# A change to a kernel

A Trainium2 kernel in raw Bass. Each change is traced through the code before it is run; then its result is given, and at the end why.

## The inputs

From the reference program:

~~~python
D_MODEL = 1024
BATCH = 1
SEQ = 256
DEPTH = 2
DEC_BATCH = 8
DEC_SEQ = 1
PAST_LEN = 1024
PAGE_SIZE = 128
N_EVEN = (DEPTH + 1) // 2
N_ODD = DEPTH // 2
H_A = 8
HD_A = 64
GDN_CONV = 4
GDN_CHUNK = 64
H_B = 8
DK_B = 64
DV_B = 64
HGRN_CHUNK = 32
H_C = 8
HD_C = 64
MOBA_BLOCK = 256
MOBA_TOPK = 3
MOBA_QBLOCK = 64
N_BUCKETS = 32
MAX_DISTANCE = 128
S5_GROUPS = 32
S5_GROUP_CH = 16
S5_STATE = 64
N_MEM = 256
MEM_H = 4
MEM_HD = 128
D_FF = 2816
FFN_CONV = 3
EPS = 1e-6
EV_IN = 4 * H_A * HD_A + 2 * H_A + H_B * (2 * DK_B + 2 * DV_B)
OD_IN = 3 * H_C * HD_C + S5_GROUPS * S5_GROUP_CH
EV_OUT = H_A * HD_A + H_B * DV_B
OD_OUT = H_C * HD_C + S5_GROUPS * S5_GROUP_CH
kernel_name = 'hybrid_gdn_hgrn2_moba_s5_decoder_step'
~~~

The reference program's inputs, by name, type and shape:

~~~text
x_prompt: float32 [1, 256, 1024]
x_sample: float32 [8, 1, 1024]
state_gdn_conv: float32 [1, 8, 3, 1536]
state_gdn: float32 [1, 8, 8, 64, 64]
state_hgrn: float32 [1, 8, 8, 64, 64]
cache_moba_k: float32 [1, 80, 128, 8, 64]
cache_moba_v: float32 [1, 80, 128, 8, 64]
state_s5_re: float32 [1, 8, 32, 64]
state_s5_im: float32 [1, 8, 32, 64]
cache_mem_k: float32 [2, 8, 256, 4, 128]
cache_mem_v: float32 [2, 8, 256, 4, 128]
state_ffn_conv: float32 [2, 8, 2, 2816]
page_table: int32 [8, 8]
mem_prompt: float32 [1, 256, 1024]
rel_bias: float32 [32, 8]
hgrn_lb_raw: float32 [3, 512]
norm_mix: float32 [2, 1024]
norm_mem: float32 [2, 1024]
norm_memkv: float32 [2, 1024]
norm_ffn: float32 [2, 1024]
mem_wq: float32 [2, 1024, 512]
mem_wkv: float32 [2, 1024, 1024]
mem_gq: float32 [2, 128]
mem_gk: float32 [2, 128]
mem_wo: float32 [2, 512, 1024]
ffn_w_gu: float32 [2, 1024, 5632]
ffn_conv_w: float32 [2, 3, 2816]
ffn_conv_b: float32 [2, 2816]
ffn_w_down: float32 [2, 2816, 1024]
ev_w_in: float32 [1, 1024, 4112]
ev_w_out: float32 [1, 1024, 1024]
gdn_conv_w: float32 [1, 4, 1536]
gdn_A_log: float32 [1, 8]
gdn_dt_bias: float32 [1, 8]
gdn_norm: float32 [1, 64]
hgrn_norm: float32 [1, 64]
od_w_in: float32 [1, 1024, 2048]
od_w_out: float32 [1, 1024, 1024]
moba_gq: float32 [1, 64]
moba_gk: float32 [1, 64]
s5_A_re: float32 [1, 32, 64]
s5_A_im: float32 [1, 32, 64]
s5_log_dt: float32 [1, 32]
s5_B_re: float32 [1, 32, 64, 16]
s5_B_im: float32 [1, 32, 64, 16]
s5_C_re: float32 [1, 32, 16, 64]
s5_C_im: float32 [1, 32, 16, 64]
s5_D: float32 [1, 32, 16]
s5_glu_w: float32 [1, 512, 1024]
~~~

## The kernel

This version passes the check below. Parts that the changes do not touch are left out, as marked.

~~~python
import math
from contextlib import ExitStack
import numpy as np
import concourse.bass as bass
from concourse import mybir
F32 = mybir.dt.float32
I32 = mybir.dt.int32
R32 = mybir.dt.float32r
ALU = mybir.AluOpType
ACT = mybir.ActivationFunctionType
AX = mybir.AxisListType.X
D = 1024
KC = D // 128
L = 256
NS = 8
T = L + NS
H = 8
HC = 4
HD = 64
CHK = 128
NCH = L // CHK
# ... lines 22 to 24 left out
DFF = 2816
FT = DFF // 128
PAGES = 8
POOL_PAGES = 80
NT = 16
# ... lines 30 to 36 stand in the diff
TWO_PI = 2.0 * math.pi
MAGIC = 12582912.0
VEC = {}
_off = 0
for _name, _w in [("norm_mix", 16), ("norm_mem", 16), ("norm_memkv", 16), ("norm_ffn", 16), ("mem_gq", 2),
                  ("mem_gk", 2), ("ffn_w", 2 * 3 * FT), ("ffn_b", 2 * FT), ("conv_w", 48), ("gdn_norm", 1),
                  ("hgrn_norm", 1), ("moba_gq", 1), ("moba_gk", 1), ("lb", 12), ("s5_re", NT), ("s5_im", NT),
                  ("s5_dt", NT), ("s5_d", 4), ("small", 2), ("relb", H), ("relb0", 1), ("w_ab", KC * 40)]:
    VEC[_name] = _off
    _off += _w
# ... lines 47 to 53 stand in the diff
    _off += _w
CONW = _off
def constants():
    c = np.zeros((128, CONW), np.float32)
    p = np.arange(128)
    def put(name, a):
        c[:a.shape[0], CON[name]:CON[name] + a.shape[1]] = a
    put("ident", np.eye(128))
    put("ones", np.ones((128, 128)))
    put("bd", (p[:, None] // 64 == p[None] // 64) * 1.0)
    put("neg", np.where(p[None] >= p[:, None], 0.0, BIG))
# ... lines 65 to 72 stand in the diff
        c[h, at:at + 64] = 1.0
    def bucket(n):
        if n < 16:
            return n
        return min(16 + int(math.log(n / 16) / math.log(8.0) * 16 + 1e-9), 31)
    for j in range(512):
        dist = j - 255
        c[32 if dist < 0 else bucket(dist), CON["hotx"] + j] = 1.0
    for k in range(1024):
        c[bucket(1024 - k), CON["hots"] + k] = 1.0
    for q in range(H):
        for j in range(4):
            c[32 * j + q, CON["sel"] + 4 * q + j] = 1.0
    put("cmask", ((p[:, None] // HCK == p[None] // HCK) & (p[None] >= p[:, None])) * 1.0)
    return c
def make_plan():
    order, slots, slot_of = [], [], {}
# ... lines 90 to 99 left out
    def stream(name, i, cols, last):
        if last is None:
            used[0] += 1
            last = ("used", used[0])
# ... lines 104 to 136 left out
    def ffn(l):
        lin(f"gu{l}", 2 * FT, 2, 2048, after=lambda m: m or order.append(("ss", "ffn", l)))
        lin(f"down{l}", KC, 1, SLOTW)
    order.append(("ab",))
    order.append(("ss", "mix", 0))
    lin("ev_in_a", 4, 2, 2048)
    lin("ev_in_a", 8, 2, 2048, 4, lambda m: order.append(("hn", "l2", m - 4)))
    order.append(("gc",))
    lin("ev_in_a", 12, 2, 2048, 8, lambda m: order.append(("hn", "l2", m - 4)))
    lin("ev_in_a", 16, 2, 2048, 12, lambda m: order.extend([(n, m - 12) for n in ("bcB", "bcG", "bcL", "gr")]))
# ... lines 147 to 163 stand in the diff
        order.extend([("u", t), ("o", t, 0), ("o", t, 1), ("S", "gdn", t)])
    lin("ev_in_b", 4, 2, 2048)
    for i in range(HC):
        order.append(("su", "gdn", i))
# ... lines 168 to 171 left out
    for t in range(NCH):
        order.extend([("htk", t), ("htv", t)])
    for g in G4:
# ... lines 175 to 177 left out
    for g in G4:
# ... lines 179 to 185 left out
    order.append(("ss", "memkv", 0))
# ... lines 187 to 189 left out
    lin("od_in", 8, 2, 2048, after=lambda m: m or order.append(("ss", "mix", 1)))
# ... lines 191 to 226 left out
def build(nc, A):
    order, slots, slot_of = make_plan()
# ... lines 229 to 237 left out
    slot_value, seen = [], [0] * SLOTS
    for s, (kind, _, _, _, _) in enumerate(slots):
        seen[s % SLOTS] += 16 * (4 if kind == "page" else 1)
        slot_value.append(seen[s % SLOTS])
    with ExitStack() as ctx:
# ... lines 243 to 248 left out
        def sem(name):
            return ctx.enter_context(nc.semaphore(name))
        banks = [ctx.enter_context(nc.psum_tensor(f"bank{i}", [128, 512], F32)) for i in range(NBANK)]
        def bank(key):
            return banks[no[key] % NBANK]
        def blocks(key, n=4, p0=0, p1=128):
# ... lines 255 to 261 left out
        sq, sq_r = split_sb("sq", [128, KC, T])
        mix, mix_r = split_sb("mix", [128, KC, T])
# ... lines 264 to 266 left out
        rs = sb("rs", [128, T])
# ... lines 268 to 272 left out
        sg = sb("sg", [128, HC, HD])
        lbt = sb("lbt", [128, 8, HC])
        par = sb("s5par", [128, 24, NT])
# ... lines 276 to 279 left out
        gcol = sb("gcol", [128, NCH, H])
        WORK = 22600
        work, work_r = split_sb("work", [128, WORK])
        def place(at, *dims, of=None):
            n = int(np.prod(dims))
            assert at + n <= WORK, (at, n)
            v = (work if of is None else of)[:, at:at + n]
            if len(dims) == 2:
                v = v.rearrange("p (a b) -> p a b", a=dims[0])
            if len(dims) == 3:
                v = v.rearrange("p (a b c) -> p a b c", a=dims[0], b=dims[1])
            if len(dims) == 4:
                v = v.rearrange("p (a b c d) -> p a b c d", a=dims[0], b=dims[1], c=dims[2])
            return v, at + n
        def cst(name, w=128, i=0, p=128):
            return con[0:p, CON[name] + i * w:CON[name] + (i + 1) * w]
        def col(name, i=0, p0=0, p1=128):
            return vec[p0:p1, VEC[name] + i:VEC[name] + i + 1]
        def cols(name, n, i=0, p0=0, p1=128):
            return vec[p0:p1, VEC[name] + i:VEC[name] + i + n]
# ... lines 300 to 305 stand in the diff
        con2_in = sem("con2_in")
        (con_in, vec_in, x_in, pages_in, hist_in, memx_in, sgs_in, shs_in, fh_in, s5_in, bias_in) = [
            sem(n) for n in ("con_in", "vec_in", "x_in", "pages_in", "hist_in", "memx_in", "sgs_in", "shs_in",
                             "fh_in", "s5_in", "bias_in")]
        act_step, dve_step, pool_step = sem("act_step"), sem("dve_step"), sem("pool_step")
        msq_ready, pages_used = sem("msq_ready"), sem("pages_used")
        sq_ready, r_ready, h_ready = sem("sq_ready"), sem("r_ready"), sem("h_ready")
        dt_ready, gate_min, gate_written = sem("dt_ready"), sem("gate_min"), sem("gate_written")
        sum_ready, x2_in, h_normed, zg_ready = [sem(n) for n in ("sum_ready", "x2_in", "h_normed", "zg_ready")]
        hsq_ready, hr_ready, hn_done = sem("hsq_ready"), sem("hr_ready"), sem("hn_done")
# ... lines 316 to 322 stand in the diff
        smax_ready, p_exp, p_ready = [sem(n) for n in ("smax_ready", "p_exp", "p_ready")]
        mx_ready, pp_ready, sel_ready, qz_ready = [sem(n) for n in ("mx_ready", "pp_ready", "sel_ready", "qz_ready")]
        fpads, fconv_done, fsilu_done, fcopy_done = [
            sem(n) for n in ("fpads", "fconv_done", "fsilu_done", "fcopy_done")]
        wh_ready, wl_ready, xh_ready, xl_ready, ah_ready, al_ready, sq_used = [
            sem(n) for n in ("wh_ready", "wl_ready", "xh_ready", "xl_ready", "ah_ready", "al_ready", "sq_used")]
        bx_stored, qk_ready = sem("bx_stored"), sem("qk_ready")
        s5_par, s5_turned, s5_g, s5_end, s5_prod, s5_hs, s5_mats = [
            sem(n) for n in ("s5_par", "s5_turned", "s5_g", "s5_end", "s5_prod", "s5_hs", "s5_mats")]
        eps_ready, relb_ready, s5_gl2 = [sem(n) for n in ("eps_ready", "relb_ready", "s5_gl2")]
        hg_stored, mem_stored, ffn_stored, kv_stored = [
            sem(n) for n in ("hg_stored", "mem_stored", "ffn_stored", "kv_stored")]
        def full(eng, key):
            eng.wait_ge(psum_full, no[key] + 1)
        def drained(eng, key):
            eng.wait_ge(psum_free[no[key] % NBANK], no[key] // NBANK + 1)
        def drain(ins, key):
            return ins.then_inc(psum_free[no[key] % NBANK], 1)
# ... lines 341 to 347 left out
        norms = [k[1:] for k in order if k[0] == "ss"]
# ... lines 349 to 351 left out
        NORM_G = {"mix": "norm_mix", "memkv": "norm_memkv", "mem": "norm_mem", "ffn": "norm_ffn"}
        G4 = [(t, p) for t in range(NCH) for p in range(2)]
# ... lines 354 to 357 left out
        qkv, e = place(e, 12, T)
        kb, e = place(e, HC, T)
        bk, e = place(e, HC, T)
        qe, e = place(e, HC, T)
        vb, e = place(e, HC, T)
        ke, e = place(e, HC, L)
        ketok, e = place(e, NCH, 512)
        vbtok, e = place(e, NCH, 512)
# ... lines 366 to 385 stand in the diff
        zh, _ = place(BK, HC, T)
        zi, _ = place(QE, HC, T)
        zf, _ = place(KE, HC, T)
        zk, e = place(KE + 4 * T, HC, T)
        fl, e = place(e, HC, L // HCK)
        assert e <= QKD
        lf, _ = place(VB, HC, L)
        bcs, _ = place(2048, HC, L)
# ... lines 394 to 398 left out
        hws2, _ = place(3204, HC, NS, HD)
        hkt, e = place(e, NCH, 512)
        assert e <= KB
        SH = [place(QKD + 256 * (k % 8), HC, HD)[0] for k in range(8)]
        hvt, _ = place(XX, NCH, 512)
        hws1, _ = place(XX, HC, NS, HD)
        shs, _ = place(0, HC, NS, HD)
# ... lines 406 to 419 left out
        act_, _ = place(0, FT, T)
# ... lines 421 to 439 left out
        spt, _ = place(e - 1024, 4, 4, 4, H)
        ssc, e = place(e, 2, 1024)
        kz, _ = place(e - 1024, HC, NS, 32)
        tb5, _ = place(e - 1024, 2, NT, 32)
# ... lines 444 to 454 left out
        xs, e2 = place(s0, 2, 2, 2, LS)
        xt5, e2 = place(e2, 2, 2, 2, LS)
        ta, e2 = place(e2, 2, 2, 2, LS)
        tb, e2 = place(e2, 2, 2, LS)
        gg, e2 = place(e2, 2, 2, 2, LS)
        first, e2 = place(e2, 2, 2, 2, LS)
# ... lines 461 to 485 left out
        def _(sp):
# ... lines 487 to 491 left out
            for s, (kind, name, i, w, _) in s_slots:
# ... lines 493 to 503 left out
                if s >= SLOTS:
                    last = slots[s - SLOTS][4]
                    if last[0] == "used":
                        sp.wait_ge(pages_used, last[1])
                    else:
                        full(sp, last)
# ... lines 510 to 514 left out
                for j, page in enumerate(numbers):
                    sp.dma_start(dst[:, 512 * j:512 * (j + 1)].unsqueeze(1),
                                 pool[bass.ds(page, 1)].rearrange("a p n -> p a n")).then_inc(ring_full[s % SLOTS], 16)
        @block.gpsimd
        def _(pool):
# ... lines 520 to 529 left out
            pool.wait_ge(hist_in, 16)
            drained(pool, ("lin", "ev_in_a", 11))
            nc.gpsimd.tensor_copy(cvo[:, :, 0:3], zqkv[:, :, 256:259])
            nc.gpsimd.tensor_copy(cvo[:, :, 3:19], ch[:, :, 8:24])
            nc.gpsimd.tensor_copy(cvo[:, :, 19:27], zqkv[:, :, 259:267]).then_inc(cvo_ready, 1)
# ... lines 535 to 552 stand in the diff
            pool.wait_ge(sgs_in, 16)
            pool.wait_ge(w_ready, 1)
            nc.gpsimd.tensor_tensor(sgs, sgs, egc[:, :, 1:9].unsqueeze(3).broadcast_to([128, HC, NS, HD]),
                                    ALU.mult).then_inc(sdec_ready, 1)
            pool.wait_ge(sst_ready, 4)
# ... lines 558 to 571 left out
            nc.gpsimd.tensor_tensor(shs, shs, zf[:, :, L:T].unsqueeze(3).broadcast_to([128, HC, NS, HD]),
                                    ALU.mult).then_inc(sdec_ready, 1)
            full(pool, ("ho", G4[3]))
            drained(pool, ("lin", "ev_in_b", 11))
            nc.gpsimd.tensor_tensor(hws2, cst("i2", 64).unsqueeze(1).unsqueeze(1).broadcast_to([128, HC, NS, HD]),
                                    zi[:, :, L:T].unsqueeze(3).broadcast_to([128, HC, NS, HD]),
# ... lines 578 to 589 left out
            def ffn_rows(l):
# ... lines 591 to 594 left out
                for i in range(FT + 2):
# ... lines 596 to 599 left out
                    if i >= 2:
                        pool.wait_ge(ah_ready, l * FT + i - 1)
                        nc.gpsimd.tensor_tensor(act_lo[:, i - 2, :], act_[:, i - 2, :],
                                                act_hi[:, i - 2, :].bitcast(F32), ALU.subtract).then_inc(al_ready, 1)
# ... lines 604 to 634 left out
        def _(act):
# ... lines 636 to 647 left out
            def norm(i):
# ... lines 649 to 659 left out
                f(rs[:, 0:w], lnb[:, 0, 0:w], ACT.Exp, scale=-0.5).then_inc(r_ready, 1)
            seen = {"hn": 0, "norm": 0}
            def squares(name, chunks=range(KC)):
                for m in chunks:
                    drained(act, ("lin", name, m))
                    f(sq[:, m, :], x[:, m, :], ACT.Square).then_inc(sq_ready, 1)
# ... lines 666 to 702 left out
            def copy_out(key, dst, src):
                full(act, key)
                drain(f(dst, src, ACT.Copy), key)
# ... lines 706 to 744 left out
            for m in range(KC):
                if m == 4:
                    act.wait_ge(x2_in, 16)
                f(sq[:, m, :], x[:, m, :], ACT.Square).then_inc(sq_ready, 1)
# ... lines 749 to 760 left out
            def in_a(m):
# ... lines 762 to 764 left out
                if 2 <= m < 14:
                    act.wait_ge(conv_done, m - 1)
                    f(qkv[:, m - 2, :], qkv[:, m - 2, :], ACT.Silu).then_inc(silu_done, 1)
            def silued(i):
                act.wait_ge(silu_done, i + 1)
                return qkv[:, i, :]
            def between(i):
# ... lines 772 to 774 left out
                if i == 4:
                    copy_out(("gc",), gcol[:, :, :], bank(("gc",))[:, 0:NCH * H].rearrange("p (t h) -> p t h", t=NCH))
# ... lines 777 to 782 left out
            for gi in range(4):
                f(dt_[:, gi, :], dt_[:, gi, :], ACT.Exp).then_inc(dt_ready, 1)
            act.wait_ge(lb_step, 1)
            f(lbt[:, 0:3, :], lbt[:, 0:3, :], ACT.Exp).then_inc(lb_step, 1)
            for t in range(NCH):
# ... lines 788 to 797 stand in the diff
                        blocks(key, 4, 64 * p, 64 * p + 64), ACT.Copy), key)
            def so_copy(name):
                copy_out(("sO", name), oT[:, :, L:T], bank(("sO", name))[:, 0:32].rearrange("p (c s) -> p c s", c=HC))
            for t in range(NCH):
                copy_out(("u", t), utok, bank(("u", t))[:, :])
# ... lines 803 to 896 left out
            def ffn(l):
# ... lines 898 to 911 left out
                for m in range(KC):
# ... lines 913 to 916 left out
                    if l == 0 and m == 1:
                        f(par[:, 0, :], cols("s5_dt", NT), ACT.Exp).then_inc(s5_par, 1)
                    if l == 0 and m == 3:
# ... lines 920 to 922 left out
                        f(par[:, 5, :], par[:, 5, :], ACT.Sin).then_inc(s5_par, 1)
# ... lines 924 to 999 left out
        def _(pe):
            at = [0]
            def begin(key):
                assert order[at[0]] == key, (order[at[0]], key)
                if at[0] >= NBANK:
                    pe.wait_ge(psum_free[at[0] % NBANK], at[0] // NBANK)
                return bank(key)
            def end(ins):
                ins.then_inc(psum_full, 1)
                at[0] += 1
            def mm(out, lhsT, rhs, start=True, stop=True):
                return nc.tensor.matmul(out, lhsT, rhs, start=start, stop=stop, skip_group_check=True)
# ... lines 1012 to 1023 left out
            def open_(key):
                assert at[0] <= no[key] < at[0] + NBANK
                if no[key] >= NBANK:
                    pe.wait_ge(psum_free[no[key] % NBANK], no[key] // NBANK)
                return bank(key)
            def close(ins, key):
                assert order[at[0]] == key
                end(ins)
# ... lines 1032 to 1035 left out
            def slot_done(ins, name, i):
                last = slots[slot_of[(name, i)]][4]
# ... lines 1038 to 1072 left out
            def transposes(key, srcs):
                b = begin(key)
                for j, v in enumerate(srcs):
                    ins = tr(b[:, 128 * j:128 * (j + 1)], v)
                end(ins)
# ... lines 1078 to 1111 left out
            def state_out(name, st, q, n):
                pe.wait_ge(sst_ready, 4 * n)
                b = begin(("sO", name))
                for c in range(HC):
                    for s in range(NS):
                        for p in range(2):
                            ps = slice(64 * p, 64 * p + 64)
# ... lines 1119 to 1128 left out
            def gate_columns():
                b = begin(("gc",))
                pe.wait_ge(gate_rows, 4)
                for t in range(NCH):
                    ins = mm(b[:, t * H:(t + 1) * H], gs[0:8, 4, t * 128:(t + 1) * 128], ident[0:8, 0:H])
                end(ins)
            def gate_rows_out(c):
# ... lines 1136 to 1139 left out
                for name, r, w in (("bcB", 0, T), ("bcG", 2, T), ("bcL", 3, L)):
                    b = begin((name, c))
                    end(mm(b[:, 0:w], cst("selc", i=c, p=8), gs[0:8, r, 0:w]))
                b = begin(("gr", c))
                for p in range(2):
                    ins = mm(b[:, p * L:(p + 1) * L], cst("selh", i=2 * c + p, p=8), gs[0:8, 4, 0:L])
                end(ins)
            for m in range(16):
                lin("ev_in_a", m, KC, 2, h, T)
                if 4 <= m < 12:
                    hn("l2", m - 4, T, bd)
                if m == 7:
                    gate_columns()
                if m >= 12:
                    gate_rows_out(m - 12)
            for t in range(NCH):
                drained(pe, ("bcL", HC - 1))
# ... lines 1157 to 1201 stand in the diff
                    drained(pe, ("S", "gdn", t - 1))
                    b = [open_(("ks", p)) for p in range(2)]
                    for c in range(HC):
                        for p in range(2):
                            ps = slice(64 * p, 64 * p + 64)
                            ins = mm(b[p][:, c * 64:(c + 1) * 64], bk[ps, c, ts], sg[ps, c, :])
                            if c == HC - 1:
                                close(ins, ("ks", p))
                    drained(pe, ("ks", 1))
# ... lines 1211 to 1217 stand in the diff
                pp = [(p, slice(64 * p, 64 * p + 64)) for p in range(2)]
                for c in range(HC):
                    cs = slice(c * 128, (c + 1) * 128)
                    if t:
                        for p, ps in pp:
                            mm(b[p][ps, cs], sg[ps, c, :], qe[ps, c, ts], True, False)
                    for p, ps in pp:
                        hh_ = 2 * c + p
                        ins = mm(b[p][ps, cs], utok[:, hh_ * 64:(hh_ + 1) * 64], blk(qkd, 2 * t + p, c), t == 0, True)
                        if c == HC - 1:
                            close(ins, ("o", t, p))
                b = begin(("S", "gdn", t))
                for hh_ in range(H):
                    ps, cs = slice(64 * (hh_ % 2), 64 * (hh_ % 2) + 64), slice(hh_ * 64, (hh_ + 1) * 64)
                    ins = mm(b[ps, (hh_ // 2) * 64:(hh_ // 2 + 1) * 64], ketok[:, t, cs], utok[:, cs])
                end(ins)
            pe.wait_ge(h_normed, 1)
            for m in range(4):
                lin("ev_in_b", m, KC, 2, h, T)
            state_update("gdn", ws2, 2)
            for m in range(4, 8):
                lin("ev_in_b", m, KC, 2, h, T)
            state_out("gdn", sgs, qkv, 1)
# ... lines 1241 to 1246 left out
            for t in range(NCH):
                ts = slice(t * 128, (t + 1) * 128)
# ... lines 1249 to 1251 left out
            for t in range(NCH):
                ts = slice(t * 128, (t + 1) * 128)
                b = [open_(("att", (t, p))) for p in range(2)]
                for c in range(HC):
                    for p in range(2):
                        ps = slice(64 * p, 64 * p + 64)
# ... lines 1258 to 1263 left out
            for k in range(L // HCK):
# ... lines 1265 to 1267 left out
                for hh_ in range(H):
                    ps, cs = slice(64 * (hh_ % 2), 64 * (hh_ % 2) + 64), slice(hh_ * 64, (hh_ + 1) * 64)
                    ins = mm(b[ps, (hh_ // 2) * 64:(hh_ // 2 + 1) * 64], hkt[rs_, t, cs], hvt[rs_, t, cs])
                end(ins)
            for t in range(NCH):
# ... lines 1273 to 1277 left out
                for c in range(HC):
                    for p, ps in pp:
                        hh_ = 2 * c + p
# ... lines 1281 to 1294 left out
            for m in range(KC):
                if m == 4:
                    norm(norms.index(("memkv", 0)))
                lin("ev_out", m, KC, 2, mix, T, lambda k: pe.wait_ge(mix_ready, k + 1))
            def memory(l):
# ... lines 1300 to 1359 left out
                for hh_ in range(MH):
                    drained(pe, ("O", f"mem{l}", hh_))
# ... lines 1362 to 1511 left out
            for p in range(2):
                ps = slice(64 * p, 64 * p + 64)
                for c in range(HC):
                    for g in range(2):
                        hh_ = 2 * c + p
# ... lines 1517 to 1536 left out
        def _(dve):
            step = Steps(dve, dve_step)
            V = nc.vector
            def tt(out, a, b, op):
                return V.tensor_tensor(out, a, b, op)
            def stt(out, a, s, b, op0, op1):
                return V.scalar_tensor_tensor(out, a, s, b, op0, op1)
# ... lines 1544 to 1578 left out
            def residual_split(name, l):
                for m in range(KC + 1):
                    if m < KC:
                        residual(name, (m,))
                    if m:
# ... lines 1584 to 1586 left out
                        stt(sq_lo[:, k, :], x[:, k, :], col("norm_ffn", KC * l + k), h_r[:, k, :].bitcast(F32),
                            ALU.mult, ALU.subtract).then_inc(xl_ready, 1)
            def headnorm(name, n, w, src, gain, dst, after=None):
                base = hn_no[(name, 0)]
                for i in (range(n) if isinstance(n, int) else n):
                    dve.wait_ge(hr_ready, base + i + 1)
                    stt(dst(i), src(i), gain(i), hr[:, (base + i) % 2, 0:w], ALU.mult, ALU.mult).then_inc(hn_done, 1)
# ... lines 1594 to 1596 left out
            def attend(name, n, hd, scale, after):
                pbuf, _ = att_buf[name]
                def scores(i):
# ... lines 1600 to 1608 left out
                    else:
                        bv = hank[:, i, 255:256]
                        bv = bass.AP(tensor=bv.tensor, offset=bv.offset, ap=[list(bv.ap[0]), [128, 2], [-1, L]])
                        drain(stt(v, sv, scale, bv, ALU.mult, ALU.add), key)
# ... lines 1613 to 1695 left out
            drain(tt(hr[32:40, 0, :], bank(("ab",))[32:40, 0:T], rs[32:40, :], ALU.mult), ("ab",))
# ... lines 1697 to 1700 left out
            def gate_decays():
# ... lines 1702 to 1704 left out
                for t in range(NCH):
                    ts = slice(t * 128, (t + 1) * 128)
                    step(V.tensor_tensor_scan(gs[0:8, 4, ts], cst("ones", p=8), gs[0:8, 1, ts], 0.0, ALU.mult, ALU.add))
# ... lines 1708 to 1719 left out
            for m in range(12):
                key = ("lin", "ev_in_a", m)
                full(dve, key)
                drain(tt(zqkv[:, m, 3:3 + T], bank(key)[:, 0:T], rs[:, :], ALU.mult), key)
# ... lines 1724 to 1740 left out
            for c in range(HC):
                key = ("lin", "ev_in_a", 12 + c)
                full(dve, key)
                drain(tt(zg[:, c, :], bank(key)[:, 0:T], rs[:, :], ALU.mult), key)
# ... lines 1745 to 1750 left out
                tt(vb[:, c, :], qkv[:, 8 + c, :], B, ALU.mult)
                drain(tt(kb[:, c, :], qkv[:, 4 + c, :], B, ALU.mult), ("bcB", c))
                drained(dve, ("bcB", c))
                tt(bk[:, c, :], kb[:, c, :], G, ALU.mult)
                tt(qe[:, c, :], qkv[:, c, :], G, ALU.mult)
                drain(V.tensor_copy(egc[:, c, :], G[:, L - 1:T]), ("bcG", c))
                drain(tt(ke[:, c, :], qkv[:, 4 + c, 0:L], E_, ALU.mult), ("bcL", c))
# ... lines 1758 to 1761 left out
                for gi, (t, p) in enumerate(G4):
                    ins = stt(dt_[:, gi, c * 128:(c + 1) * 128],
                              bank(("gr", c))[:, p * L + t * 128:p * L + (t + 1) * 128],
                              gcol[:, t, 2 * c + p:2 * c + p + 1], cst("neg"), ALU.subtract, ALU.add)
# ... lines 1766 to 1796 stand in the diff
            for p in range(2):
                full(dve, ("ks", p))
# ... lines 1799 to 1804 stand in the diff
                          ALU.mult, ALU.add)
            drain(ins, ("S", "gdn", 1))
            bc4 = lambda v: v.unsqueeze(3).broadcast_to([128, HC, NS, HD])
            bc3 = lambda v: v.unsqueeze(2).broadcast_to([128, NS, HD])
            def state_update(name, w1, st, k, n):
                for c in range(HC):
                    key = ("su", name, c)
                    full(dve, key)
                    drain(tt(w1[:, c], bank(key)[:, :].rearrange("p (s v) -> p s v", s=NS), bc3(k[:, c, L:T]),
# ... lines 1814 to 1821 left out
            step(tt(ws2, cst("i2", 64).unsqueeze(1).unsqueeze(1).broadcast_to([128, HC, NS, HD]),
                    bc4(vb[:, :, L:T]), ALU.mult))
            tt(ws2, ws2, ws1, ALU.subtract).then_inc(w_ready, 1)
            def gated(gate, at):
                def after(i):
                    tt(mix[:, at + i, :], tmp[:, i % 2, :], gate[:, i, :], ALU.mult).then_inc(mix_ready, 1)
# ... lines 1828 to 1841 left out
            tt(ch4(d1), b4, b4[:, :, mid:mid + 1].broadcast_to([128, 32, HCK]), ALU.subtract).then_inc(dec_ready, 1)
            tt(ch4(d2), b4[:, :, end_:end_ + 1].broadcast_to([128, 32, HCK]), b4, ALU.subtract).then_inc(dec_ready, 1)
# ... lines 1844 to 1853 left out
            for gi, g in enumerate(G4):
                full(dve, ("att", g))
                drain(V.copy_predicated(attb[:, gi, :].rearrange("p (n k) -> p n k", n=4),
# ... lines 1857 to 1887 left out
            def memory(l):
# ... lines 1889 to 1915 left out
                drain(V.tensor_copy(mix[:, 0:4, L:T], bank(("sx", name))[:, 0:32].rearrange("p (h s) -> p h s", h=MH)),
# ... lines 1917 to 1920 left out
            def weights_low(l, n):
# ... lines 1922 to 1925 left out
                tt(ring_r[:, s_ % SLOTS, 0:w], ring[:, s_ % SLOTS, 0:w], w_hi[:, k % 2, 0:w].bitcast(F32),
                   ALU.subtract).then_inc(wl_ready, 1)
            def ffn(l):
# ... lines 1929 to 1933 left out
                for i in range(FT + 1):
                    if 1 <= i < FT:
                        weights_low(l, i + 1)
                    if i < FT:
# ... lines 1938 to 1942 left out
                        drain(tt(g[:, 2:2 + T], bank(key)[:, 0:T], rs[:, :], ALU.mult), key)
# ... lines 1944 to 1980 left out
            dve.wait_ge(r_ready, norms.index(("mix", 1)) + 1)
            def od_in(m):
                key = ("lin", "od_in", m)
                full(dve, key)
                drain(tt(zo[:, m, :], bank(key)[:, 0:T], rs[:, :], ALU.mult), key)
            od_in(0)
            step(V.memset(relr, 0.0))
            V.tensor_copy(relr.rearrange("p (j h) -> p j h", j=4)[:, :, 0:H],
                          relb[0:32, :].unsqueeze(1).broadcast_to([32, 4, H])).then_inc(relb_ready, 1)
# ... lines 1990 to 2031 left out
            for c in range(HC):
                for p in range(2):
                    ps = slice(64 * p, 64 * p + 64)
# ... lines 2035 to 2066 left out
            def own_score():
                full(dve, ("self",))
                drain(V.tensor_scalar(gs2[:, 2, :], bank(("self",))[:, 0:2], HD ** -0.5, col("relb0"), ALU.mult, ALU.add),
                      ("self",))
            def score_rows(i):
# ... lines 2072 to 2086 left out
                drain(stt(dst, bank(key)[:, :], HD ** -0.5, bsp[:, half, :], ALU.mult, ALU.add), key)
# ... lines 2088 to 2146 left out
            def y_out(c):
# ... lines 2148 to 2152 left out
                drain(stt(tmpy[:, c, L:T], zo[:, 12 + c, L:T], col("s5_d", c), bank(key)[:, L:T], ALU.mult, ALU.add),
# ... lines 2154 to 2191 left out
            drain(tt(mix[:, 0:4, L:T], w, ob, ALU.add), ("sx", "moba"))
# ... lines 2193 to 2208 left out
            for c in range(HC):
# ... lines 2210 to 2212 left out
                drain(tt(mix[:, 4 + c, :], bank(key)[:, 0:T], tmp[:, c % 2, :], ALU.mult), key)
# ... lines 2214 to 2233 left out
    def put(name, v, at=0):
# ... lines 2235 to 2303 left out
def kernel(**inputs):
# ... lines 2305 to 2317 left out
    def rows(a):
# ... lines 2319 to 2335 left out
    return tuple(np.ascontiguousarray(a) for a in out)
~~~

## The check

Each version is built for the chip and then run in the instruction-level simulator with its race detector on. The run must end, and the outputs must be finite and agree with the reference within bounds. A version can fail by a data race, a semaphore race, a deadlock, NaN or inf, wrong values, a read of memory that it has not written, or a refusal by the build. The simulator fills memory that was never written with NaN and refuses most reads of bytes that still belong to an earlier tile.

## Change 1, to the kernel above

~~~diff
--- before.py
+++ after.py
@@ -30,7 +30,8 @@
 LS = L // 2
 EPS = 1e-6
 BIG = -1.0e30
-LEV = 7
+LEV = 6
+HB = CHK // 2
 SLOTS = 4
 SLOTW = FT * 128
 NBANK = 8
@@ -47,7 +48,8 @@
 VECW = _off
 CON = {}
 _off = 0
-for _name, _w in [("ident", 128), ("ones", 128), ("bd", 128), ("neg", 128), ("i2", 64), ("lev", LEV * 128),
+for _name, _w in [("ident", 128), ("ones", 128), ("bd", 128), ("neg", 128), ("i2", 64), ("lev", LEV * 64),
+                  ("levt", LEV * 64),
                   ("selh", H * 128), ("selc", HC * 128), ("hotx", 512), ("hots", 1024),
                   ("cmask", 128), ("sel", 4 * H)]:
     CON[_name] = _off
@@ -65,8 +67,11 @@
     put("i2", (p[:, None] % 64 == np.arange(64)[None]) * 1.0)
     for l in range(LEV):
         b = 1 << l
-        m = (p[None] // (2 * b) == p[:, None] // (2 * b)) & (p[None] // b % 2 == 1) & (p[:, None] // b % 2 == 0)
-        c[:, CON["lev"] + 128 * l:CON["lev"] + 128 * (l + 1)] = m
+        r, f = p[:, None] % 64, np.arange(64)[None]
+        m = (f // (2 * b) == r // (2 * b)) & (f // b % 2 == 1) & (r // b % 2 == 0)
+        mt_ = (f // (2 * b) == r // (2 * b)) & (r // b % 2 == 1) & (f // b % 2 == 0)
+        c[:, CON["lev"] + 64 * l:CON["lev"] + 64 * (l + 1)] = m
+        c[:, CON["levt"] + 64 * l:CON["levt"] + 64 * (l + 1)] = mt_
     for h in range(H):
         c[h, CON["selh"] + 128 * h:CON["selh"] + 128 * (h + 1)] = 1.0
         at = CON["selc"] + 64 * h
@@ -147,17 +152,20 @@
     for t in range(NCH):
         order.extend([("trk", t), ("trv", t)])
     G4 = [(t, par) for t in range(NCH) for par in range(2)]
-    for t in range(NCH):
-        order.extend([(n, (t, par)) for n in ("QK", "KK") for par in range(2)])
+    for g in G4:
+        order.append(("KK", g))
     for g in G4:
         order.append(("X1", g))
     for l in range(1, LEV):
         for g in G4:
             order.append(("T1", l, g))
         for g in G4:
-            order.append(("ZT", l, g))
-            if l < LEV - 1:
-                order.append(("Z", l, g))
+            order.append(("Z", l, g))
+        if l in (2, 3):
+            order.extend([("QK", (l - 2, par)) for par in range(2)])
+    for n in ("TL", "WL"):
+        for g in G4:
+            order.append((n, g))
     for t in range(NCH):
         if t:
             order.extend([("ks", 0), ("ks", 1)])
@@ -300,6 +308,13 @@
         ident, ones, bd = cst("ident"), cst("ones"), cst("bd")
         def four(ap):
             return ap.unsqueeze(1).broadcast_to([128, 4, 128])
+        def block_of(v, gi, row, column):
+            v = v[64 * row:64 * row + 64] if gi is None else v[64 * row:64 * row + 64, gi, :]
+            return v.rearrange("p (n k) -> p n k", n=4)[:, :, 64 * column:64 * column + 64]
+        def half_of(v, gi, row):
+            return v[64 * row:64 * row + 64, gi, :].rearrange("p (n k) -> p n k", n=4)
+        def four64(ap):
+            return ap.unsqueeze(1).broadcast_to([128, 4, 64])
         psum_full = sem("psum_full")
         psum_free = [sem(f"psum_free{i}") for i in range(NBANK)]
         ring_full = [sem(f"ring_full{i}") for i in range(SLOTS)]
@@ -316,7 +331,8 @@
         mix_ready, stored, sgs_out = sem("mix_ready"), sem("stored"), sem("sgs_out")
         pads_ready, lb_step, gate_rows, conv_done, silu_done = [
             sem(n) for n in ("pads_ready", "lb_step", "gate_rows", "conv_done", "silu_done")]
-        cvo_ready, xt_ready, ml_ready = [sem(n) for n in ("cvo_ready", "xt_ready", "ml_ready")]
+        cvo_ready, xt_ready, xt_clear, xt_wide = [
+            sem(n) for n in ("cvo_ready", "xt_ready", "xt_clear", "xt_wide")]
         w_ready, sdec_ready, sst_ready = sem("w_ready"), sem("sdec_ready"), sem("sst_ready")
         fk_ready, lf_ready, dec_ready, exp_ready, hg_dve, hg_pool, att_zero = [
             sem(n) for n in ("fk_ready", "lf_ready", "dec_ready", "exp_ready", "hg_dve", "hg_pool", "att_zero")]
@@ -366,20 +382,21 @@
         qkd, e = place(e, 4, 512)
         ws1, _ = place(e - 2048, HC, NS, HD)
         gs, _ = place(e, 5, T)
-        xx, e = place(e, 4, 512)
-        ws2, _ = place(e - 2048, HC, NS, HD)
+        xx, _ = place(e, 4, 256)
+        ws2, e = place(e, HC, NS, HD)
         dt_, e = place(e, 4, 512)
         rhst, e = place(e, 512)
         utok, e = place(e, 512)
         rmask, e = place(e, L)
         assert e <= WORK - HC * T
         zg, _ = place(WORK - HC * T, HC, T)
-        mt, _ = place(0, 4, 512)
-        ml, _ = place(2048, 2, 512)
+        mt, e2 = place(0, 4, 256)
+        moff, _ = place(e2, 4, 256)
         sgs, _ = place(0, HC, NS, HD)
         flat = "p a b -> p (a b)"
-        xt = sq[:, :, :].rearrange(flat)[:, 0:2048].rearrange("p (g n) -> p g n", g=4)
-        t1 = mix[:, :, :].rearrange(flat)[:, 0:2048].rearrange("p (g n) -> p g n", g=4)
+        xw = sq[:, :, :].rearrange(flat)[:, 0:2048].rearrange("p (g n) -> p g n", g=4)
+        t1, xt = [mix[:, :, :].rearrange(flat)[:, at:at + 1024].rearrange("p (g n) -> p g n", g=4)
+                  for at in (0, 1024)]
         KB, BK, QE, VB, KE, QKD, XX = [3204 + 12 * T + n for n in (0, 4 * T, 8 * T, 12 * T, 16 * T, 16 * T + 3072,
                                                                    16 * T + 5120)]
         zq, _ = place(KB, HC, T)
@@ -535,18 +552,16 @@
             pool.wait_ge(cvo_ready, 1)
             store(A["o_gconv"], cvo[:, :, :])
             pool.wait_ge(con2_in, 16)
-            for l in range(1, LEV):
-                for gi, g in enumerate(G4):
-                    n = (l - 1) * 4 + gi
-                    if l == 1:
-                        pool.wait_ge(xt_ready, gi + 1)
-                    if n >= 2:
-                        pn = n - 2
-                        full(pool, ("T1", pn // 4 + 1, G4[pn % 4]))
-                    nc.gpsimd.tensor_tensor(ml[:, n % 2, :].rearrange("p (n k) -> p n k", n=4),
-                                            mt[:, gi, :].rearrange("p (n k) -> p n k", n=4),
-                                            four(cst("lev", i=l)), ALU.mult).then_inc(ml_ready, 1)
-            full(pool, ("T1", LEV - 1, G4[3]))
+            nc.gpsimd.tensor_copy(xt.rearrange("p g (n k) -> p (g n) k", n=4),
+                                  cst("i2", 64).unsqueeze(1).broadcast_to([128, 16, 64])).then_inc(xt_clear, 1)
+            full(pool, ("ss", "mix", 0))
+            pool.wait_ge(xt_clear, 1)
+            nc.gpsimd.memset(xw[64:128], 0.0).then_inc(xt_clear, 1)
+            pool.wait_ge(xt_clear, 2)
+            for gi, g in enumerate(G4):
+                drained(pool, ("Z", LEV - 1, g))
+                nc.gpsimd.tensor_copy(block_of(xw, gi, 1, 1), half_of(xt, gi, 1)).then_inc(xt_wide, 1)
+            full(pool, ("TL", G4[3]))
             pool.dma_start(sgs, A["sgs"]).then_inc(sgs_in, 16)
             drained(pool, ("S", "gdn", NCH - 1))
             store(A["o_gdn"], sg[:, :, :])
@@ -788,10 +803,12 @@
                 copy_out(("trk", t), ketok[:, t, :], bank(("trk", t))[:, :])
                 copy_out(("trv", t), vbtok[:, t, :], bank(("trv", t))[:, :])
             for gi, g in enumerate(G4):
-                copy_out(("X1", g), xx[:, gi, :], bank(("X1", g))[:, :])
+                copy_out(("X1", g), xx[:, gi, :], bank(("X1", g))[:, 0:256])
             for l in range(1, LEV):
                 for gi, g in enumerate(G4):
-                    copy_out(("T1", l, g), t1[:, gi, :], bank(("T1", l, g))[:, :])
+                    copy_out(("T1", l, g), t1[:, gi, :], bank(("T1", l, g))[:, 0:256])
+            for gi, g in enumerate(G4):
+                copy_out(("TL", g), t1[64:128, gi, :], bank(("TL", g))[64:128, 0:256])
             def o_copy(key, p, at, t):
                 full(act, key)
                 drain(f(oT[64 * p:64 * p + 64, :, t * 128:(t + 1) * 128],
@@ -1157,45 +1174,65 @@
                 transposes(("trk", t), [ke[:, c, t * 128:(t + 1) * 128] for c in range(HC)])
                 transposes(("trv", t), [vb[:, c, t * 128:(t + 1) * 128] for c in range(HC)])
             kn = qkv[:, 4:8, :]
-            for t in range(NCH):
+            def head_products(name, v, t):
                 ts = slice(t * 128, (t + 1) * 128)
-                for name, v in (("QK", qkv), ("KK", kb)):
-                    b = [open_((name, (t, p))) for p in range(2)]
-                    for c in range(HC):
-                        for p in range(2):
-                            ps = slice(64 * p, 64 * p + 64)
-                            ins = mm(b[p][:, c * 128:(c + 1) * 128], kn[ps, c, ts], v[ps, c, ts])
-                            if c == HC - 1:
-                                close(ins, (name, (t, p)))
+                b = [open_((name, (t, p))) for p in range(2)]
+                for c in range(HC):
+                    for p in range(2):
+                        ps = slice(64 * p, 64 * p + 64)
+                        ins = mm(b[p][:, c * 128:(c + 1) * 128], kn[ps, c, ts], v[ps, c, ts])
+                        if c == HC - 1:
+                            close(ins, (name, (t, p)))
             def blk(v, gi, c):
                 return v[:, gi, c * 128:(c + 1) * 128]
+            rows = [slice(0, 64), slice(64, 128)]
+            def sub(v, gi, c, r):
+                return v[rows[r], gi, c * 64:(c + 1) * 64]
+            for t in range(NCH):
+                head_products("KK", kb, t)
             for gi, g in enumerate(G4):
+                b = begin(("X1", g))
                 pe.wait_ge(xt_ready, gi + 1)
-                transposes(("X1", g), [blk(xt, gi, c) for c in range(HC)])
+                for c in range(HC):
+                    for r in range(2):
+                        ins = mm(b[rows[r], c * 64:(c + 1) * 64], sub(xt, gi, c, r), ident[rows[r], rows[r]])
+                end(ins)
             for l in range(1, LEV):
                 for gi, g in enumerate(G4):
-                    n = (l - 1) * 4 + gi
                     b = begin(("T1", l, g))
-                    pe.wait_ge(ml_ready, n + 1)
                     drained(pe, ("X1", g) if l == 1 else ("Z", l - 1, g))
                     for c in range(HC):
-                        ins = mm(b[:, c * 128:(c + 1) * 128], blk(ml, n % 2, c), blk(xx, gi, c))
+                        for r in range(2):
+                            ins = mm(b[rows[r], c * 64:(c + 1) * 64], sub(mt, gi, c, r), sub(xx, gi, c, r))
                     end(ins)
                 for gi, g in enumerate(G4):
-                    b = begin(("ZT", l, g))
+                    b = begin(("Z", l, g))
                     drained(pe, ("T1", l, g))
-                    if l > 1:
-                        drained(pe, ("ZT", l - 1, g))
                     for c in range(HC):
-                        ins = mm(b[:, c * 128:(c + 1) * 128], blk(t1, gi, c), blk(xt, gi, c))
+                        for r in range(2):
+                            mm(b[rows[r], c * 64:(c + 1) * 64], sub(t1, gi, c, r), sub(xt, gi, c, r))
+                    for c in range(HC):
+                        for r in range(2):
+                            ins = mm(b[rows[r], 256 + c * 64:256 + (c + 1) * 64], sub(xt, gi, c, r), sub(t1, gi, c, r))
                     end(ins)
-                    if l < LEV - 1:
-                        b = begin(("Z", l, g))
-                        for c in range(HC):
-                            ins = mm(b[:, c * 128:(c + 1) * 128], blk(xt, gi, c), blk(t1, gi, c))
-                        end(ins)
+                if l in (2, 3):
+                    head_products("QK", qkv, l - 2)
+            for gi, g in enumerate(G4):
+                b = begin(("TL", g))
+                drained(pe, ("Z", LEV - 1, g))
+                for c in range(HC):
+                    ins = mm(b[rows[1], c * 64:(c + 1) * 64], sub(moff, gi, c, 0), sub(xx, gi, c, 0))
+                end(ins)
+            for gi, g in enumerate(G4):
+                b = begin(("WL", g))
+                drained(pe, ("TL", g))
+                for c in range(HC):
+                    ins = mm(b[rows[0], c * 64:(c + 1) * 64], sub(t1, gi, c, 1), sub(xt, gi, c, 1))
+                end(ins)
+            pe.wait_ge(xt_wide, 4)
             for g in G4:
-                drained(pe, ("ZT", LEV - 1, g))
+                drained(pe, ("WL", g))
+                drained(pe, ("QK", g))
             for t in range(NCH):
                 ts = slice(t * 128, (t + 1) * 128)
                 if t:
@@ -1211,7 +1248,7 @@
                 b = begin(("u", t))
                 for hh_ in range(H):
                     cs = slice(hh_ * 64, (hh_ + 1) * 64)
-                    ins = mm(b[:, cs], blk(xt, 2 * t + hh_ % 2, hh_ // 2), (rhst if t else vbtok[:, 0, :])[:, cs])
+                    ins = mm(b[:, cs], blk(xw, 2 * t + hh_ % 2, hh_ // 2), (rhst if t else vbtok[:, 0, :])[:, cs])
                 end(ins)
                 drained(pe, ("u", t))
                 b = [open_(("o", t, p)) for p in range(2)]
@@ -1766,31 +1803,44 @@
                 drain(ins, ("gr", c))
             dve.wait_ge(cvo_ready, 1)
             lower_bound_max()
+            heads4 = lambda v: v.rearrange("p (n k) -> p n k", n=4)
+            mask = lambda name, l: four64(cst(name, 64, l).bitcast(I32))
+            dve.wait_ge(xt_clear, 2)
             for gi, g in enumerate(G4):
-                d = dt_[:, gi, :]
                 dve.wait_ge(dt_ready, gi + 1)
-                full(dve, ("QK", g))
-                drain(tt(qkd[:, gi, :], bank(("QK", g))[:, :], d, ALU.mult), ("QK", g))
                 full(dve, ("KK", g))
-                drain(tt(mt[:, gi, :], bank(("KK", g))[:, :], d, ALU.mult), ("KK", g))
+                b = bank(("KK", g))[:, :]
+                for r in range(2):
+                    stt(half_of(mt, gi, r), block_of(b, None, r, r), -1.0, block_of(dt_, gi, r, r), ALU.mult, ALU.mult)
+                drain(stt(half_of(moff, gi, 0), block_of(b, None, 0, 1), -1.0, block_of(dt_, gi, 0, 1),
+                          ALU.mult, ALU.mult), ("KK", g))
                 drained(dve, ("KK", g))
-                m4 = mt[:, gi, :].rearrange("p (n k) -> p n k", n=4)
-                x4 = xt[:, gi, :].rearrange("p (n k) -> p n k", n=4)
-                step(stt(x4, m4, -1.0, four(cst("lev", i=0)), ALU.mult, ALU.mult))
-                tt(x4, x4, four(ident), ALU.add).then_inc(xt_ready, 1)
+                V.copy_predicated(heads4(xt[:, gi, :]), mask("lev", 0), heads4(mt[:, gi, :])).then_inc(xt_ready, 1)
             lower_bound()
             for l in range(1, LEV):
                 for gi, g in enumerate(G4):
-                    key = ("ZT", l, g)
-                    last = l == LEV - 1
-                    full(dve, key if last else ("Z", l, g))
-                    drain(tt(xt[:, gi, :], xt[:, gi, :], bank(key)[:, :], ALU.subtract), key)
-                    if not last:
-                        key = ("Z", l, g)
-                        drain(tt(xx[:, gi, :], xx[:, gi, :], bank(key)[:, :], ALU.subtract), key)
-            for k in range(KC):
-                ins = tt(h[:, k, :], h[:, k, :], rs[:, :], ALU.mult)
-            ins.then_inc(h_normed, 1)
+                    key = ("Z", l, g)
+                    full(dve, key)
+                    if l == 1:
+                        dve.wait_ge(xt_ready, gi + 1)
+                        drained(dve, ("X1", g))
+                    else:
+                        drained(dve, ("Z", l - 1, g))
+                    b = bank(key)
+                    V.copy_predicated(heads4(xt[:, gi, :]), mask("lev", l), heads4(b[:, 0:256]))
+                    drain(V.copy_predicated(heads4(xx[:, gi, :]), mask("levt", l), heads4(b[:, 256:512])), key)
+                if l in (2, 3):
+                    for p in range(2):
+                        key = ("QK", (l - 2, p))
+                        gi = 2 * (l - 2) + p
+                        full(dve, key)
+                        drain(tt(qkd[:, gi, :], bank(key)[:, :], dt_[:, gi, :], ALU.mult), key)
+            for gi, g in enumerate(G4):
+                drained(dve, ("Z", LEV - 1, g))
+                V.tensor_copy(block_of(xw, gi, 0, 0), half_of(xt, gi, 0))
+            for gi, g in enumerate(G4):
+                full(dve, ("WL", g))
+                drain(V.tensor_copy(block_of(xw, gi, 0, 1), heads4(bank(("WL", g))[0:64, 0:256])), ("WL", g))
             full(dve, ("S", "gdn", 0))
             drain(V.tensor_copy(sg[:, :, :], bank(("S", "gdn", 0))[:, 0:256].rearrange("p (c v) -> p c v", c=HC)),
                   ("S", "gdn", 0))
@@ -1799,6 +1849,9 @@
                 ap = lambda v: v.rearrange("p (c b v) -> p c b v", c=HC, b=2)[:, :, p, :]
                 drain(tt(ap(rhst), ap(vbtok[:, 1, :]), bank(("ks", p))[:, 0:256].rearrange("p (c v) -> p c v", c=HC),
                          ALU.subtract), ("ks", p))
+            for k in range(KC):
+                ins = tt(h[:, k, :], h[:, k, :], rs[:, :], ALU.mult)
+            ins.then_inc(h_normed, 1)
             full(dve, ("S", "gdn", 1))
             for c in range(HC):
                 ins = stt(sg[:, c, :], sg[:, c, :], egc[:, c, 0:1], bank(("S", "gdn", 1))[:, c * 64:(c + 1) * 64],
~~~

### Trace

1. The diff, hunk by hunk.
- `LEV` 7 to 6; `HB` added.
- Constants: `lev` becomes 6×64 columns, `levt` 6×64 is new; 896 columns become 768.
- Plan: KK×4, X1×4, then T1×4 and Z×4 per level 1..5, QK pairs after levels 2 and 3, then TL×4, WL×4. ZT is gone.
- View helpers `block_of`, `half_of`, `four64`.
- Semaphores: `ml_ready` out, `xt_clear` and `xt_wide` in.
- Buffers: `xx` 4×256, `mt` and `moff` 4×256, `xw` in `sq`, `t1` and `xt` in `mix`.
- Pool: fills `xt`, zeroes `xw[64:128]`, copies the lower diagonal blocks.
- ACT: copies 256 columns, plus TL.
- PE: 64×64 products and the new order; `u` reads `xw`.
- DVE: predicated copies, `xw` assembly, `h_normed` after ks.

2. Placement. `xx, _ = place(e, 4, 256)` does not advance `e`; `ws2, e = place(e, HC, NS, HD)` advances 2048, the old size of `xx`. So `dt_`, `rhst`, `utok` and the constants `QKD`, `XX` keep their addresses. `mt` is 0..1023 and `moff` 1024..2047, inside the old 0..3071 of `mt` and `ml`. `t1` is `mix` 0..1023 and `xt` 1024..2047 of 2112. Closed.

3. Constant shapes. `f` is [1,64] and `r` [128,1], so each mask is [128,64] and matches the slice `64*l` to `64*(l+1)`. `cst("lev", 64, l)` reads the same columns. DVE needs these after the second load: it waits `xt_clear` 2, which pool reaches only after `con2_in` 16. Which columns that load covers is left out; the old pool code also read `lev` after this wait.

4. Is post-masking the right arithmetic? `mt` holds −M on the diagonal 64-blocks, with X the block-diagonal inverse so far. T1 = mtᵀ·xx = (−M)ᵀXᵀ. The first half of Z is t1ᵀ·xt = X(−M)X; the second is xtᵀ·t1, its transpose. At a `lev` l position the row lies in an even b-block and the column in the odd block beside it. X is block diagonal at size b, so only that off-diagonal block of M enters. The old entry there was zero, so copying equals adding. `levt` is the transposed mask. Diagonal entries of `mt` do not reach these positions. Level 0 writes −M over the identity from `i2`. Levels 0..5 give 64×64 inverses.

5. The joining block. For [[A,B],[0,C]] the inverse's upper right is −A⁻¹BC⁻¹. `moff` is −B on partitions 0..63. TL = moffᵀ·xx₀ = (−A⁻¹B)ᵀ, at partitions 64..127. WL = t1₁ᵀ·xt₁ = −A⁻¹BC⁻¹ at partitions 0..63, copied to block (0,1). Signs and partitions agree.

6. Is all of `xw` written before `u`? Block (0,0): DVE from `xt`. Block (0,1): DVE from WL. Block (1,0): zero from `memset(xw[64:128], 0.0)`. Block (1,1): pool. PE waits `xt_wide` 4 and `drained(WL)` for each g; the (0,0) copies precede the WL drains on DVE, whose queue the Trainium skill's PSUM page calls strict FIFO. Zeroing precedes the pool copy by `xt_clear` 2. Complete.

7. Does the memset hit `sq` while PE still reads it for the first norm? `full(pool, ("ss", "mix", 0))` waits for that matmul. DVE's first write to `xw` follows `xt_clear` 2. After that, `mix` holds `xt` from the pool fill. Whether any left-out line uses `mix` as early scratch cannot be seen; the printed first use outside `t1` is `gated`, which follows the o products.

8. Banks, numbering KK g0 as 0: X1 4..7, T1(1) 8..11, Z(1) 12..15, T1(2) 16..19, Z(2) 20..23, QK(0) 24..25, T1(3) 26..29, Z(3) 30..33, QK(1) 34..35. T1(1,g0) reuses the bank of KK g0, drained before `xt_ready`. Entry 24 reuses that of T1(2,g0), drained by ACT. Z(3,g2) at 32 reuses QK(0,0); DVE drains that after Z(2) and before Z(3). Its product needs no inverse result. T1(4) at 36..39 reuses 28..31: two T1(3), two Z(3), all drained earlier. TL and WL reuse entries eight back of the same sequence. PE emission matches the plan, including the two-bank opens. No cycle.

9. Is there a cycle at the front? DVE waits for pool's `xt_clear` 2, which needs `con2_in`, an old norm sum and `cvo_ready`, not DVE work after the wait. ACT's X1 needs `xt_ready`, which DVE gives after KK and `dt_ready`. The moved `h_normed` is needed by PE only after S 1, while DVE's preceding ks wait needs PE's earlier work. It closes.

10. Orders per level. T1(l,g) waits for the Z(l−1,g) drain, attached to the `xx` write; the `xt` write precedes it in order. ACT overwrites `t1` only after T1(l,g) is full, hence after Z(l−1,g) read it. DVE writes `xt` and `xx` only after Z(l,g) is full, when PE has read both. At l=1 it also waits `xt_ready` and the X1 drain; later, its own preceding Z drain. `mt` is read by DVE after `drained(dve, ("KK", g))`.

11. Could row tiles collide in one bank? In X1, T1 and Z, r=0 writes partitions 0..63 and r=1 writes 64..127: different quadrants. The Trainium skill's PSUM page measures the row-tile error within one bank × quadrant, and it clears bits per quadrant, leaving data. It also quotes AWS's broader warning for row tiles of one bank. TL uses only row half 0, WL only half 1. Every product starts fresh, so clearing Z's first-half bits does no harm.

12. Operand legality. Each `stt` has one PSUM input, and its `dt_` block starts on the same partition half. In the predicated copies the mask, `mt` and destination start at partition 0; the data is one PSUM view for Z. The float 1.0 mask bits are nonzero as integers. Pool touches no PSUM. `xt.rearrange` merges strides 256 and 64 into 16 runs of 64: legal.

13. Reuse afterwards. The `sgs` load over 0..2047 waits for TL g3 full, after PE's last `mt` and `moff` reads. `qkd` is guarded by the added QK drains. `ws2` over `xx` is written after `u`. `h` changes only after its first projections were drained.

14. No fault follows from the printed lines. The riskiest access is the early pool fill and memset in `mix` and `sq`; the `sq` half is closed by the wait on `("ss", "mix", 0)`, and the `mix` half only by the absence of a printed earlier user. The forecast is a pass, with unseen uses of `mix` and the row-tile sharing as the remaining risk.

Verdict before the run: it passes the check (chance of passing: 83 in 100).

### Result

The version passed the check. It also gave the right result on a Trainium2 chip.

## Why change 1 passed

A near version failed with a data race:

~~~text
RaceCondition: Serialization hazard (Pool instruction with Q7 core 4 writing SBUF partitions 64-79 then Pool instruction with Q7 core 0 writing SBUF partitions 64-79): the earlier instruction is Pool instruction #13 and engine Pool is only synchronized with Pool instructions through #11 when the current instruction issues; two Q7 cores both reading, or both writing, the same 16 SBUF partitions at the same time can corrupt data and hang the Pool engine (seen on trn2 hardware). Make the Pool engine wait for the earlier instruction's completion before it issues the current one.
Earlier instruction:
[cut]
~~~

From that version to this one:

~~~diff
--- before.py
+++ after.py
@@ -556,4 +556,5 @@
                                   cst("i2", 64).unsqueeze(1).broadcast_to([128, 16, 64])).then_inc(xt_clear, 1)
             full(pool, ("ss", "mix", 0))
+            pool.wait_ge(xt_clear, 1)
             nc.gpsimd.memset(xw[64:128], 0.0).then_inc(xt_clear, 1)
             pool.wait_ge(xt_clear, 2)
~~~

The easiest break is on Pool. The `tensor_copy` into `xt` spans 128 partitions from 0, so core 4 serves 64-79. The next instruction, `nc.gpsimd.memset(xw[64:128], 0.0)`, starts at partition 64, so core 0 serves 64-79. The destinations do not overlap (`xt` lies in `mix`, `xw` in `sq`), yet two cores would write the same 16 partitions.

`pool.wait_ge(xt_clear, 1)` makes Pool wait for the copy's own increment. The near version lacks only that line, and its message reports core 4 and then core 0 writing 64-79 with the earlier instruction unsynchronized. It gives #13 without the instruction text, but the one added wait, on the copy's increment and ahead of the memset, removes the race, and the later copies already follow `pool.wait_ge(xt_clear, 2)`, so the pair is this copy and memset. `full(pool, ("ss", "mix", 0))` waits for PE, not the copy.

The rule comes from the message; the GPSIMD page of the Trainium skill agrees that consecutive Pool instructions are no barrier between cores.

Later shifts are ordered too. The copies into `block_of(xw, gi, 1, 1)` also start at 64 and follow `pool.wait_ge(xt_clear, 2)`. The next printed Pool compute, the 128-partition `sgs` product, follows `drained(pool, ("S", "gdn", NCH - 1))`, whose PE work follows `pe.wait_ge(xt_wide, 4)`.

The trace in hindsight. The forecast was right. Steps 4, 5, 8 and 10 carry the algebra, banks and buffer orders, and their numbers recount correctly. The deciding check is absent: step 6 orders the zeroing before the later Pool copy by `xt_clear` 2, but no step asks what orders the 128-partition fill before the memset that starts at 64. Step 14 ranks early use of `mix` and `sq` as riskiest instead. Steps 3 and 7 rested on left-out lines, the extent of the second constant load and earlier use of `mix`; the pass settles both for this kernel. The right result on a chip also supports step 11's quadrant reading of the row tiles here.

To carry over. When a change adds consecutive Pool compute instructions whose operands start at different partitions, recount which core serves each 16-partition group and look for a wait on the earlier instruction's completion, even if they touch different tensors.
